# A change to a kernel

A Trainium2 kernel in Tile. Each change is traced through the code before it is run; then its result is given, and at the end why.

## The inputs

From the reference program:

~~~python
D_MODEL = 1024
BATCH = 1
SEQ = 512
DEPTH = 1
N_HEADS = 8
HEAD_DIM = 64
V_DIM = 2 * HEAD_DIM
QK_WIDTH = N_HEADS * 2 * HEAD_DIM
ATTN_WIDTH = N_HEADS * V_DIM
LRU_WIDTH = D_MODEL
LRU_BLOCKS = 8
LRU_BLOCK = LRU_WIDTH // LRU_BLOCKS
CONV_WIDTH = 4
LRU_C = 8.0
D_FF = 4 * D_MODEL
N_BUCKETS = 32
MAX_DISTANCE = 128
Q_BLOCK = 128
EPS = 1e-6
IN_WIDTH = 3 * QK_WIDTH // 2 * 0 + QK_WIDTH + QK_WIDTH + ATTN_WIDTH + 2 * LRU_WIDTH + 2 * D_MODEL
kernel_name = 'hybrid_diffattn_rglru_gated_block'
_drawn_inputs = setup_inputs
def setup_inputs(seed: int = 0) -> dict:
    key = jax.random.key(seed)
    ks = jax.random.split(key, 24)
    f32 = jnp.float32
    nrm = lambda k, shape, scale: jax.random.normal(k, shape, f32) * scale
    gain = lambda k, shape: 1.0 + 0.05 * jax.random.normal(k, shape, f32)
    x = jax.random.normal(ks[0], (BATCH, SEQ, D_MODEL), f32)
    u = jax.random.uniform(ks[15], (DEPTH, LRU_WIDTH), f32, minval=0.9, maxval=0.999)
    a0 = u ** (1.0 / LRU_C)
    lru_lambda = jnp.log(a0) - jnp.log1p(-a0)
    return {
        'x': x,
        'norm_mix_g': gain(ks[1], (DEPTH, D_MODEL)),
        'w_in': nrm(ks[2], (DEPTH, D_MODEL, IN_WIDTH), D_MODEL ** -0.5),
        'q_norm_g': gain(ks[3], (DEPTH, HEAD_DIM)),
        'k_norm_g': gain(ks[4], (DEPTH, HEAD_DIM)),
        'lambda_q1': nrm(ks[5], (DEPTH, HEAD_DIM), 0.1),
        'lambda_k1': nrm(ks[6], (DEPTH, HEAD_DIM), 0.1),
        'lambda_q2': nrm(ks[7], (DEPTH, HEAD_DIM), 0.1),
        'lambda_k2': nrm(ks[8], (DEPTH, HEAD_DIM), 0.1),
        'subln_g': gain(ks[9], (DEPTH, V_DIM)),
        'conv_w': nrm(ks[10], (DEPTH, CONV_WIDTH, LRU_WIDTH), CONV_WIDTH ** -0.5),
        'conv_b': nrm(ks[11], (DEPTH, LRU_WIDTH), 0.02),
        'w_rg_a': nrm(ks[12], (DEPTH, LRU_BLOCKS, LRU_BLOCK, LRU_BLOCK), LRU_BLOCK ** -0.5),
        'b_rg_a': nrm(ks[13], (DEPTH, LRU_BLOCKS, LRU_BLOCK), 0.02),
        'w_rg_x': nrm(ks[14], (DEPTH, LRU_BLOCKS, LRU_BLOCK, LRU_BLOCK), LRU_BLOCK ** -0.5),
        'b_rg_x': nrm(ks[16], (DEPTH, LRU_BLOCKS, LRU_BLOCK), 0.02),
        'lru_lambda': lru_lambda,
        'w_proj_attn': nrm(ks[17], (DEPTH, ATTN_WIDTH, D_MODEL), ATTN_WIDTH ** -0.5),
        'w_proj_rnn': nrm(ks[18], (DEPTH, LRU_WIDTH, D_MODEL), LRU_WIDTH ** -0.5),
        'w_out': nrm(ks[19], (DEPTH, D_MODEL, D_MODEL), D_MODEL ** -0.5),
        'norm_mlp_g': gain(ks[20], (DEPTH, D_MODEL)),
        'w_up': nrm(ks[21], (DEPTH, D_MODEL, D_FF), D_MODEL ** -0.5),
        'w_down': nrm(ks[22], (DEPTH, D_FF, D_MODEL), D_FF ** -0.5),
        'rel_bias': nrm(ks[23], (N_BUCKETS, N_HEADS), 0.5),
    }
def setup_inputs(seed=0):
    import zlib
    import numpy as np
    out = dict(_drawn_inputs(seed))
    spreads = {}
    factors = {'k_norm_g': 2.701, 'lambda_q1': 64.0, 'lambda_k2': 3.396, 'b_rg_a': 64.0, 'b_rg_x': 39.255}
    for name, (base, spread) in spreads.items():
        noise = np.random.default_rng([zlib.crc32(name.encode()), seed]).standard_normal(out[name].shape)
        drawn = base * np.exp(spread * noise) if base else spread * noise
        out[name] = __import__('jax').numpy.asarray(drawn.astype(out[name].dtype))
    for name, factor in factors.items():
        out[name] = (out[name] * factor).astype(out[name].dtype)
    return out
~~~

## The kernel

This version passes the check below. Parts that the changes do not touch are left out, as marked.

~~~python
import math
from contextlib import ExitStack
import numpy as np
import concourse.bass as bass
import concourse.tile as tile
from concourse import mybir
from concourse.masks import make_identity
from concourse._compat import with_exitstack
F32 = mybir.dt.float32
F32R = mybir.dt.float32r
I32 = mybir.dt.int32
AF = mybir.ActivationFunctionType
# ... lines 13 to 15 left out
P = 128
S = 512
DM = 1024
NT = S // P
KT = DM // P
# ... lines 21 to 27 left out
C_CW, C_CB, C_BA, C_BX, C_LM, C_QG, C_KG, C_SG, C_G1, C_G2 = 0, 32, 40, 48, 56, 64, 65, 66, 67, 75
NSM = 83
@with_exitstack
def tile_block(ctx: ExitStack, tc: tile.TileContext, x, w_in, w_rga, w_rgx, w_pa, w_pr, w_o,
               w_up, w_dn, rel_bias, smalls, lamv, onehot, out):
    nc = tc.nc
    cp = ctx.enter_context(tc.tile_pool(name="cp", bufs=1))
    dp = ctx.enter_context(tc.tile_pool(name="dp", bufs=1, space=bass.MemoryType.DRAM))
    wp = ctx.enter_context(tc.tile_pool(name="wp", bufs=3))
    hp = ctx.enter_context(tc.tile_pool(name="hp", bufs=1))
    sm = ctx.enter_context(tc.tile_pool(name="sm", bufs=4))
    es_ps = ExitStack()
    def psum_pool(name):
        es_ps.close()
        return es_ps.enter_context(tc.tile_pool(name=name, bufs=1, space=bass.MemoryType.PSUM, reuse_waits="tile"))
# ... lines 43 to 51 left out
                ins = f(*a, **k)
                i = ins.ins if hasattr(ins, "ins") else ins
                if self.engine in last:
                    tc.add_manual_dep(i, last[self.engine], ORDER, reason="order")
                last[self.engine] = i.name
                return ins
            return go
    V, A, G, T = InOrder(nc.vector), InOrder(nc.scalar), InOrder(nc.gpsimd), nc.tensor
    def psum(tag):
        return pp.tile([P, 512], F32, tag=tag, name=tag, bufs=nb[tag])
    slots = [4]
# ... lines 63 to 69 stand in the diff
            return self
# ... lines 71 to 81 stand in the diff
            assert pool or slots[0] > 0
            slots[0] -= 0 if pool else 1
            self.fetch()
            n = len(self.units)
            raw, a = self.raw[n], self.reqs[n][1]
            hi, lo = ((pool or wp).tile([P, a, 1024 // a], F32R, tag=t, name=t, bufs=2 if pool else 4) for t in ("whi", "wlo"))
            A.copy(hi, raw)
            V.tensor_tensor(out=lo, in0=raw, in1=hi.bitcast(F32), op=ALU.subtract)
            self.raw[n] = None
            self.units.append((hi, lo))
            self.fetch()
        def pump(self):
            if slots[0] > 0 and len(self.units) < min(len(self.reqs), self.pos + self.ahead):
                self.cast()
        def get(self):
            if len(self.units) == self.pos:
                self.cast()
            self.pos += 1
            return self.units[self.pos - 1]
        def free(self):
            slots[0] += 1
    def mm3(o, l, r, first, last):
        T.matmul(o, l[0], r[0], start=first, stop=False)
        T.matmul(o, l[0], r[1], start=False, stop=False)
        T.matmul(o, l[1], r[0], start=False, stop=last)
    def split(hi, lo, src, scale=None):
        if scale is None:
            A.copy(hi, src)
            V.tensor_tensor(out=lo, in0=src, in1=hi.bitcast(F32), op=ALU.subtract)
        else:
            A.activation(hi, src, AF.Copy, scale=scale)
            V.scalar_tensor_tensor(out=lo, in0=src, scalar=scale, in1=hi.bitcast(F32), op0=ALU.mult, op1=ALU.subtract)
    def cols_proj(ws, acts, done, by_col=False, nu=2):
        kn = 4 * nu
        going.append(1)
        if by_col:
            us, ps = [ws.get() for _ in range(nu)], []
            for c in range(2):
                cs = slice(c * P, (c + 1) * P)
                ps.append(psum("acc"))
                for k in range(kn):
                    hi, lo = us[k // 4]
                    mm3(ps[c], (hi[:, k % 4, cs], lo[:, k % 4, cs]), acts(k), k == 0, k == kn - 1)
                    if k % 4 == 3:
                        if c == 1:
                            ws.free()
                        else:
                            ws.pump()
                        if c + k == kn:
                            done(ps)
# ... lines 132 to 135 left out
        for u in range(nu):
            hi, lo = ws.get()
            for k in range(4):
                kk = 4 * u + k
                r = acts(kk)
                for c in range(2):
                    cs = slice(c * P, (c + 1) * P)
                    mm3(ps[c], (hi[:, k, cs], lo[:, k, cs]), r, kk == 0, kk == kn - 1)
                if k == 3:
                    ws.free()
                if kk == kn - 1:
                    done(ps)
                    going.pop()
                ws.pump()
                yield 1.3
    def run(g):
        for _ in g:
            pass
    owed, going = [0.0], []
    def fill_in(filler, amount):
        owed[0] += amount
        while owed[0] > 0:
            got = next(filler, None)
            if got is None:
                owed[0] = 0.0
                break
# ... lines 162 to 168 left out
    G.memset(ones, 1.0)
    warm = cp.tile([P, 1], F32, name="warm")
    A.activation(warm, ones, AF.Tanh)
    mhalf = cp.tile([P, 16], F32, name="mhalf")
    G.memset(mhalf, -0.5)
    def rstd_of(dst, ss, n, width):
        t = sm.tile([P, width], F32, tag="ms", name="ms")
        V.tensor_scalar(out=t, in0=ss, scalar1=1.0 / n, scalar2=EPS, op0=ALU.mult, op1=ALU.add)
        G.tensor_tensor(out=dst, in0=t, in1=mhalf[:, :width], op=ALU.pow)
    hT = hp.tile([P, 2, KT, S], F32R, tag="hT", name="hT")
    hT = [hT[:, j] for j in range(2)]
    smt = cp.tile([P, NSM], F32, name="smt")
# ... lines 181 to 185 left out
    def tok_proj(bank, ws, t):
# ... lines 187 to 192 left out
        wa.pump()
# ... lines 194 to 198 left out
            wa.cols(w_in, o + 256 * j)
    wa.cols(w_in, OGA + 768)
    for j in range(4):
        wa.cols(w_in, OGR + 256 * j)
    for j in range(4):
        wa.cols(w_pa, 256 * j)
    wb = Weights(1, 1)
    for j in range(4):
        wb.cols(w_in, OX + 256 * j).cols(w_in, OG + 256 * j)
    for j in range(4):
        wb.cols(w_pr, 256 * j)
# ... lines 210 to 217 stand in the diff
    def weight_sums():
# ... lines 219 to 236 stand in the diff
        ws_owed[0] += amount
        while ws_owed[0] >= 1.0:
            ws_owed[0] -= 1.0
            next(ws_gen, None)
    R, aT, mT = [None] * KT, [None] * NH, [None] * KT
    tgr, tga = [None] * KT, [None] * KT
    es_act = ExitStack()
    actp = es_act.enter_context(tc.tile_pool(name="actp", bufs=16, side="right", reuse_waits="tile"))
    def unit(name, dt=F32R):
        return actp.tile([P, 2, S], dt, tag="unit", name=name)
    def gate_out(dst, j, ps, rb=None):
        u = unit("gate", F32)
        for c in range(2):
            src = ps[c]
            if rb is not None:
                src = u[:, c, :]
                V.tensor_tensor(out=src, in0=ps[c], in1=rb, op=ALU.mult)
            A.activation(u[:, c, :], src, AF.Tanh, scale=0.5)
            dst[2 * j + c] = u[:, c, :]
    with tc.tile_pool(name="p1", bufs=1) as p1:
        on = p1.tile([P, P], F32, name="on")
        G.memset(on, 1.0)
# ... lines 259 to 261 left out
        for n in range(16):
            T.matmul(pw[:, :256], zero[:, :P], zero, start=True, stop=True)
        ssq = p1.tile([P, S], F32, name="ssq")
        xT = p1.tile([P, KT, S], F32, name="xT")
        hu = [p1.tile([P, KT, S], F32R, name=f"hu{z}", tag=f"hu{z}") for z in range(2)]
        raws = [[(wp if u else p1).tile([P, 4, 256], F32, name="wraw", tag="wraw", bufs=2) for u in range(2)] for z in range(2)]
        pieces = ((0, 1), (1, 2), (2, 4), (4, 6), (6, 8))
        for k0, k1 in pieces:
            nc.sync.dma_start(xT[:, k0:k1, :], x[k0 * P:k1 * P, :].rearrange("(k p) s -> p k s", p=P))
            if k0 == 0:
                nc.sync.dma_start(smt, smalls)
            for z in range(2):
                c0 = 256 * (k0 % 4)
                nc.sync.dma_start(raws[z][k0 // 4][:, k0 % 4:(k1 - 1) % 4 + 1, :],
                                  w_in[k0 // 4, OGA // 256 + z][:, c0:c0 + 256 * (k1 - k0)].rearrange("p (k c) -> p k c", c=256))
        wa.fetch()
        ws = [[[wp.tile([P, 4, 256], F32R, tag=t, name=t, bufs=4) for t in ("whi", "wlo")] for u in range(2)] for z in range(2)]
        ps = [[psum("at"), psum("at")] for z in range(2)]
        for k0, k1 in pieces:
            u, kk = k0 // 4, slice(k0 % 4, (k1 - 1) % 4 + 1)
            for k in range(k0, k1):
                split(hu[0][:, k, :], hu[1][:, k, :], xT[:, k, :], smt[:, C_G1 + k:C_G1 + k + 1])
                if k == k0:
                    for z in range(2):
                        split(ws[z][u][0][:, kk, :], ws[z][u][1][:, kk, :], raws[z][u][:, kk, :])
            for k in range(k0, k1):
                sq = ssq if k == 0 else p1.tile([P, S], F32, tag="sq", name="sq", bufs=2)
                A.activation(sq, xT[:, k, :], AF.Square)
                if k:
                    V.tensor_tensor(out=ssq, in0=ssq, in1=sq, op=ALU.add)
# ... lines 292 to 299 left out
        slots[0] = 2
        wa.cast()
        pr = psum("at")
        for t in range(NT):
            T.matmul(pr[:, t:t + 1], ssq[:, t * P:(t + 1) * P], ones, start=True, stop=True)
        rs = sm.tile([P, NT], F32, tag="rs4", name="rs4")
        rstd_of(rs, pr[:, :NT], DM, NT)
        dg = p1.tile([P, S], F32, name="dg", tag="sq", bufs=2)
        for t in range(NT):
            A.activation(dg[:, t * P:(t + 1) * P], ident, AF.Copy, scale=rs[:, t:t + 1])
        two(6)
        wa.cast()
        rb = p1.tile([P, S], F32, name="rb")
        gu = cols_proj(wa, lambda k: (hu[0][:, k, :], hu[1][:, k, :]), lambda ps: gate_out(tga, 2, ps, rb))
        pb = psum("acc")
        T.matmul(pb, on, dg, start=True, stop=True)
        V.tensor_copy(rb, pb)
        two(7)
        slots[0] += 2
        for k in range(KT + 1):
            if k < KT:
                V.tensor_tensor(out=xT[:, k, :], in0=xT[:, k, :], in1=rb, op=ALU.mult)
            if k > 0:
                split(hT[0][:, k - 1, :], hT[1][:, k - 1, :], xT[:, k - 1, :], smt[:, C_G1 + k - 1:C_G1 + k])
                next(gu)
        wa.pump()
# ... lines 326 to 328 left out
    V.tensor_scalar(out=qg, in0=smt[:, C_QG:C_QG + 1], scalar1=0.125, scalar2=None, op0=ALU.mult)
    kg = smt[:, C_KG:C_KG + 1]
    sg = cp.tile([P, 1], F32, name="sg")
    V.tensor_scalar(out=sg, in0=smt[:, C_SG:C_SG + 1], scalar1=1.0 - LAMBDA_INIT, scalar2=None, op0=ALU.mult)
    hb = cp.tile([P, 16], F32, name="hb")
    V.tensor_scalar(out=hb, in0=smt[:, C_BA:C_BA + 16], scalar1=0.5, scalar2=None, op0=ALU.mult)
    lneg = cp.tile([P, 1], F32, name="lneg")
    sp = cp.tile([P, 2, KT], F32, name="sp")
    tdram = dp.tile([NH, TW], F32, name="tdram")
    trep = [dp.tile([1, P * TW], F32, name=f"trep{h}", tag=f"trep{h}") for h in range(NH)]
    rdram = dp.tile([NH, S], F32, name="rdram")
    es_at = ExitStack()
    wk = es_at.enter_context(tc.tile_pool(name="wk", bufs=1, reuse_waits="tile"))
    toep = [wk.tile([P, S], F32, tag=f"toep{h}", name=f"toep{h}") for h in range(NH)]
    PT = []
    for half in range(2):
        PT.append([wk.tile([P, 2 + 2 * half, 256], F32R, name=f"pt{half}{z}", tag=f"pt{half}{z}") for z in range(2)])
        for z in range(2):
            G.memset(PT[half][z][:, 1 + 2 * half, 0:P].bitcast(F32), 0.0)
    def work(name):
        return wk.tile([P, S], F32, tag="pe", name=name, bufs=5)
    def bias_table():
        parts = ((0, 512), (512, 128))
        ohs = []
        for c0, n in parts:
            o = work("oh")
            nc.sync.dma_start(o[:64, :n], onehot[:, c0:c0 + n])
            ohs.append(o)
        rb = sm.tile([64, 32], F32, name="rbt", tag="rbt", bufs=1)
        G.memset(rb, 0.0)
        G.memset(rb[32:33, :], MASKED)
        nc.sync.dma_start(rb[0:NBUCKET, 0:NH], rel_bias)
        yield
        for (c0, n), o in zip(parts, ohs):
            ps = psum("at")
            T.matmul(ps[:32, :n], rb, o[:64, :n], start=True, stop=True)
            tb = work("tb")
            V.tensor_copy(tb[:32, :n], ps[:32, :n])
            nc.sync.dma_start(tdram[:, c0:c0 + n], tb[:NH, :n])
        yield
        for h in range(NH):
            nc.sync.dma_start(trep[h].rearrange("o (r y) -> o r y", r=P),
                              tdram[h:h + 1, :].rearrange("h (o y) -> h o y", o=1).broadcast_to([1, P, TW]))
            yield
            t0 = trep[h][0:1, :]
            nc.sync.dma_start(toep[h], bass.AP(tensor=t0.tensor, offset=t0.offset + 127, ap=[[TW - 1, P], [1, S]]))
    def lam_diff(lt):
        lv = lt[:, :256].rearrange("p (a b c) -> p a b c", a=2, b=2)
        pv = lt[:, 256:384].rearrange("p (a c) -> p a c", a=2)
        V.tensor_tensor(out=pv, in0=lv[:, :, 0, :], in1=lv[:, :, 1, :], op=ALU.mult)
        t2 = lambda n: sm.tile([P, 2], F32, name=n, tag=n, bufs=1)
        ls, le = t2("ls"), t2("le")
        V.tensor_reduce(out=ls, in_=pv, axis=AX.X, op=ALU.add)
        A.activation(le, ls, AF.Exp)
        V.scalar_tensor_tensor(out=lneg, in0=le[:, 1:2], scalar=-LAMBDA_INIT, in1=le[:, 0:1], op0=ALU.add, op1=ALU.subtract)
    def softplus():
        lam = smt[:, C_LM:C_LM + KT]
        t8 = lambda n: sm.tile([P, KT], F32, name=n, tag=n, bufs=1)
        ab, e, den, s, s2, po, tmp, mx = (t8(n) for n in ("ab", "e", "den", "s", "s2", "po", "tmp", "mxl"))
        V.tensor_scalar(out=mx, in0=lam, scalar1=-1.0, scalar2=0.0, op0=ALU.mult, op1=ALU.max)
        V.memset(po, 1.0 / 17.0)
        A.activation(ab, lam, AF.Abs)
        A.activation(e, ab, AF.Exp, scale=-1.0)
        yield
        V.tensor_scalar(out=den, in0=e, scalar1=2.0, scalar2=None, op0=ALU.add)
# ... lines 394 to 396 left out
        V.tensor_tensor(out=s, in0=e, in1=tmp, op=ALU.mult)
        yield
        V.tensor_tensor(out=s2, in0=s, in1=s, op=ALU.mult)
# ... lines 400 to 405 left out
        V.tensor_tensor(out=tmp, in0=po, in1=s, op=ALU.mult)
        yield
        V.scalar_tensor_tensor(out=den, in0=tmp, scalar=2.0, in1=mx, op0=ALU.mult, op1=ALU.add)
        yield
        V.tensor_scalar(out=sp[:, 0, :], in0=den, scalar1=-4.0, scalar2=None, op0=ALU.mult)
        V.tensor_scalar(out=sp[:, 1, :], in0=den, scalar1=2.0, scalar2=None, op0=ALU.mult)
        yield
    def qkv_pair(j, qk, v):
# ... lines 414 to 432 left out
        def turn(qi, qn, gsc, hh):
            ps = psum("at")
            for t in range(NT):
                c0 = 256 * (t % 2) + P * hh
                T.transpose(out=ps[:, t * P:(t + 1) * P], in_=qn[t // 2][:, c0:c0 + P], identity=ident)
# ... lines 438 to 443 left out
        for o, qi, gsc in ((OQ, 0, qg), (OK_, 1, kg), (OV, None, None)):
            for t, cost in enumerate(proj(o, banks[o])):
                half.append(None)
# ... lines 447 to 449 left out
                if t % 2 == 1:
# ... lines 451 to 453 left out
                    else:
                        vt = wk.tile([P, 2, 2, 256], F32R, tag="v", name="v", bufs=4)
                        split(vt[:, 0], vt[:, 1], b.rearrange("p (t c) -> p t c", t=2))
                        v.append(vt)
                if pend and t >= 2:
                    turn(*pend.pop(0))
                    cost += 0.45
                yield cost
# ... lines 462 to 467 left out
    def attention(fills, qks, vs, pads):
# ... lines 469 to 471 left out
        def logits(s):
# ... lines 473 to 477 left out
            for a, (x0, y0) in enumerate(((0, 0), (0, 1), (1, 0))):
                for c in range(2):
                    r = slice(64 * c, 64 * c + 64)
                    T.matmul(lg[c][:, :N], qT[r, x0, i * P:(i + 1) * P], kT[r, y0, :N], start=a == 0, stop=a == 2)
            st[s] = lg
        def soft_a(s):
# ... lines 484 to 487 left out
            pe = [work("pe") for _ in range(2)]
            for c in range(2):
                V.tensor_tensor_reduce(out=pe[c][:, :n], in0=lg[c][:, :n], in1=toep[h][:, 384 - P * i:512], scale=1.0,
                                       scalar=-3e38, op0=ALU.add, op1=ALU.max, accum_out=mx[:, c:c + 1])
            nm = sm.tile([P, 2], F32, tag="nm", name="nm")
            V.tensor_scalar(out=nm, in0=mx, scalar1=-1.0, scalar2=None, op0=ALU.mult)
            sums = sm.tile([P, 2], F32, tag="sums", name="sums")
            for c in range(2):
                A.activation(pe[c][:, :n], pe[c][:, :n], AF.Exp, bias=nm[:, c:c + 1], accum_out=sums[:, c:c + 1])
            st[s] = pe, sums
        def soft_b(s):
# ... lines 499 to 501 left out
            V.reciprocal(rc, sums)
            r2 = sm.tile([P, 1], F32, tag="r2", name="r2")
            V.tensor_scalar(out=r2, in0=rc[:, 1:2], scalar1=lneg, scalar2=None, op0=ALU.mult)
            V.tensor_scalar(out=pe[0][:, :n], in0=pe[0][:, :n], scalar1=rc[:, 0:1], scalar2=None, op0=ALU.mult)
            V.scalar_tensor_tensor(out=pe[0][:, :n], in0=pe[1][:, :n], scalar=r2, in1=pe[0][:, :n], op0=ALU.mult, op1=ALU.add)
            st[s] = pe[0]
        def turn(s):
            i = s % NT
            tp = psum("at")
            for b in range(i + 1):
                T.transpose(out=tp[:, b * P:(b + 1) * P], in_=st[s][:, b * P:(b + 1) * P], identity=ident)
# ... lines 513 to 528 left out
        def post_a(h):
            o = st["av", h]
            of = wk.tile([P, S], F32, tag="of", name="of", bufs=2)
            sq = wk.tile([P, S], F32, tag="osq", name="osq")
            A.copy(of, o)
            A.activation(sq, o, AF.Square)
            st["of", h] = of, sq
        def post_b(h):
            of, sq = st["of", h]
            ps = psum("at")
            for t in range(NT):
                T.matmul(ps[:, t:t + 1], sq[:, t * P:(t + 1) * P], ones, start=True, stop=True)
            rs = sm.tile([P, NT], F32, tag="rs4", name="rs4")
            rstd_of(rs, ps[:, :NT], P, NT)
            G.dma_start(rdram[h, :].rearrange("(p t) -> p t", p=P), rs)
        def post_c(h):
            rb_ = wk.tile([P, S], F32, tag="osq", name="rb")
            G.dma_start(rb_, rdram[h:h + 1, :].broadcast_to([P, S]))
            st["rb", h] = rb_
        def post_d(h):
            of = st["of", h][0]
            ov = of.rearrange("e (t p) -> e p t", t=NT)
            V.tensor_tensor(out=ov, in0=ov, in1=st["rb", h].rearrange("e (p t) -> e p t", t=NT), op=ALU.mult)
            aT[h] = unit("aT")
            split(aT[h][:, 0, :], aT[h][:, 1, :], of, sg)
        acts = {}
        def at(step, f, *a):
            acts.setdefault(step, []).append((f, a))
# ... lines 557 to 570 left out
        for step in sorted(acts):
            j = step // (2 * NT)
            if step >= 37:
                wb.pump()
            if step == 30:
                wa.ahead = wa.raws = 1
            if step == 36:
                wb.fetch()
            if step % (2 * NT) == 0 and j < NH // 2:
                run(fills[j])
                owed[0] = 0.0
            while step == NT * NH + 6 and going:
                next(ga)
            for f, a in sorted(acts[step], key=lambda z: order.index(z[0])):
# ... lines 585 to 591 stand in the diff
        def w2(name, dt=F32, bufs=2):
            return rp.tile([P, S], dt, tag=name, name=name, bufs=bufs)
        graw = rp.tile([P, 2, 2, P], F32, tag="graw", name="graw")
        for z, wsrc in enumerate((w_rga, w_rgx)):
            nc.sync.dma_start(graw[:, z], wsrc[2 * j:2 * j + 2].rearrange("n e f -> e n f"))
        gw = [rp.tile([P, 2, 2, P], F32R, tag=f"gw{z}", name=f"gw{z}") for z in range(2)]
        c1 = math.sqrt(2.0 / math.pi)
        d = [dict() for _ in range(2)]
        both = range(2)
        cw = lambda tap, c: smt[:, C_CW + 8 * tap + 2 * j + c:C_CW + 8 * tap + 2 * j + c + 1]
        def conv(px):
            def head():
                split(gw[0], gw[1], graw)
                for c in both:
                    t = 2 * j + c
                    d[c]["xc"] = w2("xc")
                    A.activation(d[c]["xc"], px[c], AF.Identity, scale=cw(3, c), bias=smt[:, C_CB + t:C_CB + t + 1])
            def tap(n):
                sh = 3 - n
                for c in both:
                    xc = d[c]["xc"]
                    V.scalar_tensor_tensor(out=xc[:, sh:], in0=px[c][:, :S - sh], scalar=cw(n, c), in1=xc[:, sh:], op0=ALU.mult, op1=ALU.add)
            def tail():
                for c in both:
                    d[c]["x2"] = w2("xh", F32R), w2("xl", F32R)
                    split(*d[c]["x2"], d[c]["xc"])
            return [head] + [lambda n=n: tap(n) for n in range(3)] + [tail]
        def gelu(pg):
            def a():
                for c in both:
                    d[c]["q"] = w2("q")
                    A.activation(d[c]["q"], pg[c], AF.Square)
                for c in both:
                    V.tensor_scalar(out=d[c]["q"], in0=d[c]["q"], scalar1=0.044715 * c1, scalar2=c1, op0=ALU.mult, op1=ALU.add)
            def b():
                for c in both:
                    V.tensor_tensor(out=d[c]["q"], in0=pg[c], in1=d[c]["q"], op=ALU.mult)
                for c in both:
                    A.activation(d[c]["q"], d[c]["q"], AF.Tanh)
            def e():
                for c in both:
                    V.scalar_tensor_tensor(out=d[c]["q"], in0=d[c]["q"], scalar=1.0, in1=pg[c], op0=ALU.add, op1=ALU.mult)
            return [a, b, e]
        def gates():
            for c in both:
                t = 2 * j + c
                th = []
                for z in range(2):
                    ps = psum("at")
                    mm3(ps, (gw[0][:, z, c, :], gw[1][:, z, c, :]), d[c]["x2"], True, True)
                    tt = w2(f"tt{z}")
                    A.activation(tt, ps, AF.Tanh, scale=0.5, bias=hb[:, 8 * z + t:8 * z + t + 1])
                    th.append(tt)
                d[c]["th"] = th
                ae = d[c]["ae"] = w2("ae")
                A.activation(ae, th[0], AF.Exp, scale=sp[:, 0, t:t + 1], bias=sp[:, 0, t:t + 1])
                A.activation(th[0], th[0], AF.Tanh, scale=sp[:, 1, t:t + 1], bias=sp[:, 1, t:t + 1])
        def lru():
            def a():
                for c in both:
                    w, ae = d[c]["th"][0], d[c]["ae"]
                    V.scalar_tensor_tensor(out=w, in0=ae, scalar=1.0, in1=w, op0=ALU.add, op1=ALU.mult)
            def b():
                for c in both:
                    w, ae = d[c]["th"][0], d[c]["ae"]
                    V.scalar_tensor_tensor(out=ae, in0=w, scalar=2.0, in1=w, op0=ALU.subtract, op1=ALU.mult)
                for c in both:
                    A.activation(d[c]["ae"], d[c]["ae"], AF.Sqrt, scale=-0.25)
            def e():
                for c in both:
                    V.scalar_tensor_tensor(out=d[c]["th"][1], in0=d[c]["th"][1], scalar=1.0, in1=d[c]["xc"], op0=ALU.add, op1=ALU.mult)
            def f():
                for c in both:
                    w = d[c]["th"][0]
                    A.activation(w, w, AF.Identity, scale=-1.0, bias=ones)
            def g():
                for c in both:
                    V.tensor_tensor(out=d[c]["th"][1], in0=d[c]["th"][1], in1=d[c]["ae"], op=ALU.mult)
            def h():
                for c in both:
                    V.tensor_tensor_scan(out=d[c]["ae"], data0=d[c]["th"][0], data1=d[c]["th"][1], initial=0.0, op0=ALU.mult, op1=ALU.add)
            def i():
                for c in both:
                    V.scalar_tensor_tensor(out=d[c]["q"], in0=d[c]["q"], scalar=0.5, in1=d[c]["ae"], op0=ALU.mult, op1=ALU.mult)
            def k():
                for c in both:
                    t = 2 * j + c
                    R[t] = rp.tile([P, 2, S], F32R, tag="R", name="R", bufs=8)
# ... lines 680 to 682 left out
    def gate(dst, js):
        for j in js:
            yield from cols_proj(wa, h_act, lambda ps: gate_out(dst, j, ps), nb["at"] == 5)
    def y_attn():
        for j in range(4):
            def done(ps, j=j):
                for c in range(2):
                    d = tga[2 * j + c]
                    V.scalar_tensor_tensor(out=d, in0=d, scalar=1.0, in1=ps[c], op0=ALU.add, op1=ALU.mult)
            yield from cols_proj(wa, lambda k: (aT[k][:, 0, :], aT[k][:, 1, :]), done)
    def y_rnn(mh):
        for j in range(4):
            def done(ps, j=j):
                for c in range(2):
                    t = 2 * j + c
                    m = tgr[t]
                    V.scalar_tensor_tensor(out=m, in0=m, scalar=1.0, in1=ps[c], op0=ALU.add, op1=ALU.mult)
                    V.tensor_tensor(out=m, in0=m, in1=tga[t], op=ALU.add)
                    mT[t] = mh[0][:, t, :], mh[1][:, t, :]
                    split(mT[t][0], mT[t][1], m, 0.5)
            yield from cols_proj(wb, lambda k: (R[k][:, 0, :], R[k][:, 1, :]), done)
# ... lines 704 to 707 left out
    nc.sync.dma_start(lt[:, :256].rearrange("p (a b c) -> p a b c", a=2, b=2),
                      lamv.rearrange("(o a b c) -> o a b c", o=1, a=2, b=2).broadcast_to([P, 2, 2, 64]))
    spg = softplus()
    qks, vs = [{} for _ in range(4)], [[] for _ in range(4)]
    attention([qkv_pair(j, qks[j], vs[j]) for j in range(4)] + [ga], qks, vs, [3.6] * 4 + [2.8])
    while going:
        next(ga)
    wb.pump()
    es_at.close()
    pp = psum_pool("ppb")
    nb = {"acc": 6, "at": 2}
    with tc.tile_pool(name="rp", bufs=1, reuse_waits="tile") as rp:
        fill = chain(ga, y_attn())
# ... lines 721 to 727 stand in the diff
                spare[0] -= 1
                side.pop(0)()
            spare[0] = min(spare[0], 1)
        keep = []
        pend = None
        for j in range(4):
            conv, gelu, gates, lru = rnn_chunk(j, rp)
            for n, cost in enumerate(cols_proj(wb, h_act, keep.append)):
                if pend and n == 2:
                    pend[0]()
                    side.extend(pend[1]())
                    pend = None
                tick(cost)
            side[:0] = conv(keep.pop())
            for cost in cols_proj(wb, h_act, keep.append):
                tick(cost)
            side.extend(gelu(keep.pop()))
            pend = gates, lru
        tick(2.6)
        pend[0]()
        side.extend(pend[1]())
        wa.ahead = 2
        while side:
            tick(4.0)
        run(fill)
        wb.ahead, wb.raws = 3, 2
# ... lines 754 to 760 stand in the diff
    fin = ctx.enter_context(tc.tile_pool(name="fin", bufs=1, reuse_waits="tile"))
    x2 = fin.tile([P, KT, S], F32, name="x2")
    for k in range(0, KT, 2):
# ... lines 764 to 770 stand in the diff
    ssq = scratch[:, 1, :]
    RAW, SUM = slice(0, 3), slice(3, 7)
    FORM = {"M1": 0, "M4": 1, "M2": 2, "M7": 3, "M5": 4, "M6": 5, "M3": 6}
    def hi_part(dst, src):
        A.copy(dst[:, 0], src)
# ... lines 776 to 800 stand in the diff
            for c in range(2):
                t = 2 * j + c
                sq = ssq if t == 0 else scratch[:, 2 + t % 2, :]
                A.activation(sq, x2[:, t, :], AF.Square)
                if t:
# ... lines 806 to 811 stand in the diff
            v = DU.index((kind, ch, 0))
            every = range(4)
            if kind == "down" or ch == 0:
# ... lines 815 to 829 stand in the diff
        while freed[0] < len(ops) and ops[freed[0]] in finished:
            freed[0] += 1
            wb.free()
    clk, due = [0.0], []
    def later(us, f):
        due.append((clk[0] + us, f))
    def tick(us):
        clk[0] += us
        for d in sorted(due, key=lambda d: d[0]):
            if d[0] <= clk[0]:
                due.remove(d)
                d[1]()
# ... lines 842 to 882 stand in the diff
                later(w[4 + 2 * k], lambda o=o, i=i: lo_part(o, i))
    def relu2(f):
        A.activation(f, f, AF.Relu)
        A.activation(f, f, AF.Square)
    def down_out(v, p, X, Y, Z):
        ch, m = DU[v][1:]
        part = lambda c, h: x2[:, 4 * m + 2 * c:4 * m + 2 * c + 2, 256 * h:256 * h + 256]
        for q, ps, c, h, op in (("M1", Y, 0, 0, ALU.add), ("M2", X, 0, 0, ALU.add), ("M6", Y, 1, 0, None), ("M5", Z, 1, 1, ALU.add),
                                ("M7", Y, 1, 1, None), ("M3", Z, 1, 0, ALU.add), ("M4", Y, 0, 1, ALU.add)):
            if q == p:
                o = part(c, h)
                if op is None:
                    V.tensor_tensor(out=o, in0=o, in1=ps, op=ALU.subtract)
                else:
                    V.tensor_tensor(out=o, in0=ps, in1=o, op=op)
                if ch == 3 and p in ("M2", "M7", "M3", "M4"):
                    s = slice(256 * h, 256 * h + 256)
                    V.tensor_tensor(out=o, in0=o, in1=r2[:, s].rearrange("p (o s) -> p o s", o=1).broadcast_to([P, 2, 256]), op=ALU.mult)
                    t = 4 * m + 2 * c
                    nc.sync.dma_start(out[t * P:(t + 2) * P, s].rearrange("(u p) s -> p u s", p=P), o)
    def norm2():
        s2 = fin.tile([P, 2, S], F32R, tag="fs", name="s2")
        split(s2[:, 0], s2[:, 1], ssq)
# ... lines 906 to 924 stand in the diff
    for s, (v, p, pairs) in enumerate(steps):
        kind, ch, m = DU[v]
        if v not in banks:
            banks[v] = [psum("acc") for _ in range(3)]
# ... lines 929 to 940 stand in the diff
        for u in range(2):
            for n, i in enumerate(pairs):
                a = src[i // 2]
                for e, (l, r) in enumerate(((hi, 0), (hi, 1), (lo, 0))):
                    T.matmul(b[:, 256 * u:256 * u + 256], l[:, i, P * u:P * u + P], a[:, r, f, i % 2],
                             start=p in ("M1", "M2", "M5") and k == n == u == e == 0, stop=k + n == 3 and e == 2, skip_group_check=True)
        if seen[v, p] == 4:
            finish((v, p))
            (up_out if kind == "up" else down_out)(v, p, two(X), two(Y), two(Z))
        tick(STEP * len(pairs) / 4)
        if s == 9:
            norm2()
        prep(0.4)
# ... lines 954 to 964 left out
def kernel(**inputs):
# ... lines 966 to 976 left out
    ins = dict(x=g["x"][0].T, w_in=tiled(g["w_in"][0]), w_rga=g["w_rg_a"][0], w_rgx=g["w_rg_x"][0], w_pa=tiled(g["w_proj_attn"][0]),
# ... lines 978 to 981 left out
    for name, a in ins.items():
        a = np.ascontiguousarray(a)
        arrays[f"in_{name}_dram"] = a
        args.append(nc.dram_tensor(f"in_{name}_dram", a.shape, mybir.dt.from_np(a.dtype), kind="ExternalInput").ap())
    args.append(nc.dram_tensor("out_0_dram", (DM, S), F32, kind="ExternalOutput").ap())
# ... lines 987 to 989 left out
    return r.results[0]["out_0_dram"].T.reshape(1, S, DM)
~~~

## The check

Each version is built for the chip and then run in the instruction-level simulator with its race detector on. The run must end, and the outputs must be finite and agree with the reference within bounds. A version can fail by a data race, a semaphore race, a deadlock, NaN or inf, wrong values, a read of memory that it has not written, or a refusal by the build. The simulator fills memory that was never written with NaN and refuses most reads of bytes that still belong to an earlier tile. Tile gives a tile its slot at its first write; tiles of one tag take their slots in the order in which the code first writes them, while other ready work may be reordered; a deadlock over slots is found when the kernel is built.

## Change 1, to the kernel above

~~~diff
--- before.py
+++ after.py
@@ -63,7 +63,7 @@
     class Weights:
         def __init__(self, ahead, raws):
             self.reqs, self.raw, self.units = [], [], []
-            self.pos, self.done, self.ahead, self.raws, self.extra = 0, 0, ahead, raws, None
+            self.pos, self.done, self.ahead, self.raws = 0, 0, ahead, raws
         def cols(self, w, c0, k0=0, n=KT):
             for k0 in range(k0, k0 + n, 4):
                 self.reqs.append((w[k0 // 4, c0 // 256], 4))
@@ -71,11 +71,7 @@
         def fetch(self):
             while len(self.raw) < min(len(self.reqs), len(self.units) + self.raws):
                 src, a = self.reqs[len(self.raw)]
-                n = len(self.raw)
-                if self.extra is None or n % 3 < 2:
-                    raw = wp.tile([P, a, 1024 // a], F32, tag="wraw", name="wraw", bufs=2)
-                else:
-                    raw = self.extra.tile([P, a, 1024 // a], F32, tag="wrax", name="wraw")
+                raw = wp.tile([P, a, 1024 // a], F32, tag="wraw", name="wraw", bufs=2)
                 nc.sync.dma_start(raw, src.rearrange("p (k c) -> p k c", k=a))
                 self.raw.append(raw)
         def cast(self, pool=None):
@@ -210,8 +206,8 @@
     for j in range(4):
         wb.cols(w_o, 256 * j)
     DU = [(kind, ch, m) for ch in range(4) for kind in ("up", "down") for m in range(2)]
-    sums13 = [dp.tile([2, P, 1024], F32, name=f"ta{v}", tag=f"ta{v}") for v in range(16)]
-    sums42 = [dp.tile([2, P, 1024], F32, name=f"tb{v}", tag=f"tb{v}") for v in range(16)]
+    UP = [v for v in range(16) if DU[v][0] == "up"]
+    sums13, sums42 = ({v: dp.tile([2, P, 1024], F32, name=f"t{z}{v}", tag=f"t{z}{v}") for v in UP} for z in "ab")
     def blocks(v):
         kind, ch, m = DU[v]
         return (w_up if kind == "up" else w_dn)[2 * ch + m].rearrange("a b p c -> (a b) p c")
@@ -219,18 +215,18 @@
         def init(v):
             A.dma_start(sums13[v], blocks(v)[0:4:3])
             A.dma_start(sums42[v], blocks(v)[2:4])
-        init(0)
-        for n in range(18):
-            if n + 1 < 16:
-                init(n + 1)
-            if n < 16:
-                G.dma_start(sums13[n], blocks(n)[1:2].broadcast_to([2, P, 1024]), accum_op=ALU.add, max_dma_last_dim=8192)
+        init(UP[0])
+        for n in range(10):
+            if n + 1 < 8:
+                init(UP[n + 1])
+            if n < 8:
+                G.dma_start(sums13[UP[n]], blocks(UP[n])[1:2].broadcast_to([2, P, 1024]), accum_op=ALU.add, max_dma_last_dim=8192)
                 yield
-            if 0 <= n - 1 < 16:
-                G.dma_start(sums42[n - 1][1], sums13[n - 1][0], accum_op=ALU.add, max_dma_last_dim=8192)
+            if 0 <= n - 1 < 8:
+                G.dma_start(sums42[UP[n - 1]][1], sums13[UP[n - 1]][0], accum_op=ALU.add, max_dma_last_dim=8192)
                 yield
             if 0 <= n - 2:
-                G.dma_start(sums42[n - 2][0], sums42[n - 2][1], accum_op=ALU.add, max_dma_last_dim=8192)
+                G.dma_start(sums42[UP[n - 2]][0], sums42[UP[n - 2]][1], accum_op=ALU.add, max_dma_last_dim=8192)
                 yield
     ws_gen, ws_owed = weight_sums(), [0.0]
     def prep(amount):
@@ -585,7 +581,7 @@
                 f(*a)
             next(bt, None)
             next(spg, None)
-            prep(0.75)
+            prep(0.5)
             if step < NT * NH + 6:
                 fill_in(fills[min(j + 1, NH // 2)], pads[min(j, NH // 2)])
     def rnn_chunk(j, rp):
@@ -721,7 +717,7 @@
         side = []
         spare = [0]
         def tick(cost):
-            prep(0.16 * cost)
+            prep(0.08 * cost)
             fill_in(fill, cost * 0.35)
             spare[0] += 1
             while side and spare[0] > 0:
@@ -754,7 +750,7 @@
         mh = hp.tile([P, 2, KT, S], F32R, tag="hT", name="mT")
         mh = [mh[:, j] for j in range(2)]
         for _ in y_rnn(mh):
-            prep(0.21)
+            prep(0.15)
     es_act.close()
     pp = psum_pool("ppc")
     nb = {"acc": 8}
@@ -764,7 +760,6 @@
         nc.sync.dma_start(x2[:, k:k + 2, :], x[k * P:(k + 2) * P, :].rearrange("(k p) s -> p k s", p=P))
     onesr = fin.tile([P, P], F32R, name="onesr")
     r2 = fin.tile([P, S], F32, name="r2")
-    msq = fin.tile([P, S], F32, name="msq")
     scratch = fin.tile([P, 6, S], F32, tag="us", name="scratch")
     V.memset(scratch[:, 0, :P], 1.0)
     V.tensor_copy(onesr, scratch[:, 0, :P])
@@ -776,25 +771,33 @@
     def lo_part(dst, src):
         V.tensor_tensor(out=dst[:, 1], in0=src, in1=dst[:, 0].bitcast(F32), op=ALU.subtract)
     def act_sums(f, fs):
-        V.tensor_tensor(out=fs[:, 0:2], in0=f[:, 0:2], in1=f[:, 1:3], op=ALU.subtract)
-        V.tensor_tensor(out=fs[:, 2], in0=fs[:, 1], in1=f[:, 0], op=ALU.subtract)
-        V.tensor_tensor(out=fs[:, 3], in0=f[:, 3], in1=fs[:, 2], op=ALU.add)
+        V.tensor_tensor(out=fs[:, 1], in0=f[1], in1=f[2], op=ALU.subtract)
+        V.tensor_tensor(out=fs[:, 0], in0=f[0], in1=f[1], op=ALU.subtract)
+        V.tensor_tensor(out=fs[:, 2], in0=fs[:, 1], in1=f[0], op=ALU.subtract)
+        V.tensor_tensor(out=fs[:, 3], in0=f[3], in1=fs[:, 2], op=ALU.add)
+    def form_tile():
+        return (fin.tile([P, 2, 256], F32, tag="f0", name="f0", bufs=2), fin.tile([P, 3, 2, 256], F32, tag="fa", name="fa"))
     h2s = [fin.tile([P, 2, 7, 2, 256], F32R, tag=f"h2s{j}", name=f"h2s{j}") for j in range(2)]
     owing = []
     def merged(j):
         def done(ps):
-            f = fin.tile([P, 4, 2, 256], F32, tag="fa", name="h2f", bufs=2)[:, :, 0, :]
+            f0, f1 = form_tile()
             d = h2s[j // 2][:, :, :, j % 2, :]
+            f = f0[:, 0, :], f1[:, 0, 0, :], f1[:, 1, 0, :], f1[:, 2, 0, :]
             for c in range(2):
                 t = 2 * j + c
                 V.tensor_tensor(out=x2[:, t, :], in0=ps[c], in1=x2[:, t, :], op=ALU.add)
-                dst = f[:, 0:2] if c == 0 else f[:, 3:1:-1]
-                A.activation(dst, x2[:, t, :].rearrange("p (h s) -> p h s", h=2), AF.Copy, scale=smt[:, C_G2 + t:C_G2 + t + 1])
+                g2 = smt[:, C_G2 + t:C_G2 + t + 1]
+                if c == 0:
+                    for h in range(2):
+                        A.activation(f[h], x2[:, t, 256 * h:256 * h + 256], AF.Copy, scale=g2)
+                else:
+                    A.activation(f1[:, 2:0:-1, 0, :], x2[:, t, :].rearrange("p (h s) -> p h s", h=2), AF.Copy, scale=g2)
             fs = fin.tile([P, 4, 2, 256], F32, tag="fs", name="h2fs")[:, :, 0, :]
-            for src, dst in ((f[:, 0:4:2], d[:, :, 0:2]), (f[:, 3:4], d[:, :, 2:3])):
+            for src, dst in ((f[0], d[:, :, 0]), (f1[:, 1:3, 0, :], d[:, :, 1:3])):
                 hi_part(dst, src)
             act_sums(f, fs)
-            for src, dst in ((f[:, 0:4:2], d[:, :, 0:2]), (f[:, 3:4], d[:, :, 2:3])):
+            for src, dst in ((f[0], d[:, :, 0]), (f1[:, 1:3, 0, :], d[:, :, 1:3])):
                 lo_part(dst, src)
             hi_part(d[:, :, SUM], fs)
             lo_part(d[:, :, SUM], fs)
@@ -806,6 +809,7 @@
                     owing.append(lambda sq=sq: V.tensor_tensor(out=ssq, in0=ssq, in1=sq, op=ALU.add))
         return cols_proj(wb, lambda k: mT[k], done)
     TAIL = ("M6", "M5", "M7", "M3", "M4")
+    ORD = {"up": ("M1", "M2", "M6", "M5", "M7", "M3", "M4"), "down": ("M1", "M5", "M6", "M2", "M7", "M3", "M4")}
     steps = []
     for ch in range(4):
         for kind in ("up", "down"):
@@ -815,15 +819,82 @@
                 g, r = (range(2), range(2, 4)) if kind == "down" else (range(3), range(3, 4))
                 steps += [(v, "M1", g), (v, "M2", g), (v, "M5", g), (v + 1, "M1", g), (v, "M1", r), (v, "M2", r), (v + 1, "M1", r)]
                 steps += [(v, p, r if p == "M5" else every) for p in TAIL]
-                steps += [(v + 1, p, every) for p in ("M2",) + TAIL]
+                steps += [(v + 1, p, every) for p in ORD[kind][1:]]
             else:
-                steps += [(u, p, every) for u in (v, v + 1) for p in ("M1", "M2") + TAIL]
+                steps += [(u, p, every) for u in (v, v + 1) for p in ORD[kind]]
     ops = list(dict.fromkeys((v, p) for v, p, _ in steps))
     number = {o: n for n, o in enumerate(ops)}
-    base = len(wb.reqs)
+    loads, need = [], []
     for v, p in ops:
-        b = blocks(v)
-        wb.reqs.append(({"M1": b[0], "M2": b[2], "M3": b[3], "M5": sums13[v][0], "M7": sums13[v][1], "M6": sums42[v][1], "M4": sums42[v][0]}[p], 4))
+        up, b = DU[v][0] == "up", blocks(v)
+        if up:
+            need.append(len(loads) + 1)
+            loads.append((v, p, {"M1": b[0], "M2": b[2], "M3": b[3], "M5": sums13[v][0], "M7": sums13[v][1], "M6": sums42[v][1], "M4": sums42[v][0]}[p]))
+        else:
+            for q, n in (("M1", 0), ("T", 1), ("M3", 3), ("M2", 2)):
+                if p == "M1":
+                    loads.append((v, q, b[n]))
+            need.append(None)
+    raw, dead, units = {}, set(), []
+    n_load, n_free = [0], [0]
+    EARLY = 3
+    def load():
+        while n_load[0] < len(loads) and n_load[0] < n_free[0] + 5:
+            n = n_load[0]
+            if n < EARLY or len(wb.raw) == len(wb.reqs):
+                v, p, src = loads[n]
+                t = fin.tile([P, 4, 256], F32, tag="rx", name="raw", bufs=3) if n % 5 < 3 else wp.tile([P, 4, 256], F32, tag="wraw", name="raw", bufs=2)
+                nc.sync.dma_start(t, src.rearrange("p (k c) -> p k c", k=4))
+                raw[v, p] = t
+                n_load[0] += 1
+            else:
+                break
+    def drop(v, p):
+        dead.add((v, p))
+        while n_free[0] < n_load[0] and loads[n_free[0]][:2] in dead:
+            n_free[0] += 1
+    def mcast():
+        n = len(units)
+        v, p = ops[n]
+        load()
+        up = DU[v][0] == "up"
+        slots[0] -= 1
+        def plus(x, y):
+            V.tensor_tensor(out=raw[v, x], in0=raw[v, x], in1=raw[v, y], op=ALU.add)
+        if not up:
+            if p == "M5":
+                plus("M1", "T")
+            elif p == "M6":
+                plus("M1", "M3")
+            elif p == "M7":
+                plus("T", "M3")
+        src = raw[v, p if up else {"M5": "M1", "M6": "M1", "M7": "T", "M4": "M2"}.get(p, p)]
+        hi, lo = (wp.tile([P, 4, 256], F32R, tag=t, name=t, bufs=4) for t in ("whi", "wlo"))
+        A.copy(hi, src)
+        V.tensor_tensor(out=lo, in0=src, in1=hi.bitcast(F32), op=ALU.subtract)
+        units.append((hi, lo))
+        if up:
+            drop(v, p)
+        else:
+            done = {q for w, q in ops[:n + 1] if w == v}
+            if p in ("M2", "M6") and {"M2", "M6"} <= done:
+                plus("M2", "M1")
+                drop(v, "M1")
+            elif p == "M7":
+                drop(v, "T")
+            elif p == "M3":
+                drop(v, "M3")
+            elif p == "M4":
+                drop(v, "M2")
+        load()
+    def can_cast():
+        n = len(units)
+        if n >= len(ops) or slots[0] <= 0:
+            return False
+        load()
+        v, p = ops[n]
+        want = (p,) if DU[v][0] == "up" else {"M1": ("M1",), "M2": ("M2",), "M5": ("M1", "T"), "M6": ("M1", "M3"), "M7": ("T", "M3"), "M3": ("M3",), "M4": ("M2",)}[p]
+        return all((v, q) in raw for q in want)
     finished, freed = set(), [0]
     def finish(o):
         finished.add(o)
@@ -842,41 +913,44 @@
     two = lambda b: b.rearrange("p (u s) -> p u s", u=2)
     us, acts = [None, None], {}
     STEP = 2.83
-    WHEN = ((1.1 * STEP, 2.1 * STEP, 1.1 * STEP, 2.1 * STEP, 3.1 * STEP, 3.1 * STEP, 4.1 * STEP),
+    WHEN = ((0.5 * STEP, 1.2 * STEP, 1.1 * STEP, 2.1 * STEP, 3.1 * STEP, 3.1 * STEP, 4.1 * STEP),
             (0.0, STEP + 0.1, 0.0, STEP + 0.1, STEP + 1.5, STEP + 0.1, STEP + 3.0))
     def up_out(v, p, X, Y, Z):
         m = DU[v][2]
         if p == "M1":
-            acts[v] = fin.tile([P, 4, 2, 256], F32, tag="fa", name="fa", bufs=2)
+            acts[v] = [fin.tile([P, 2, 256], F32, tag="f0", name="f0", bufs=2), None]
             us[m] = hp.tile([P, 2, 7, 2, 256], F32R, tag="hT", name="us0") if m == 0 else fin.tile([P, 2, 7, 2, 256], F32R, tag="us", name="us1")
-        f, d = acts[v], us[m]
+        elif acts[v][1] is None:
+            acts[v][1] = fin.tile([P, 3, 2, 256], F32, tag="fa", name="fa")
+        f0, f1 = acts[v]
+        d = us[m]
         if p == "M1":
-            A.copy(f[:, 0], Y)
+            A.copy(f0, Y)
         elif p == "M2":
-            V.tensor_tensor(out=f[:, 0], in0=X, in1=f[:, 0], op=ALU.add)
-            later(1.1 * STEP, lambda: relu2(f[:, 0]))
-            later(1.1 * STEP, lambda: hi_part(d[:, :, 0], f[:, 0]))
-            later(2.1 * STEP, lambda: lo_part(d[:, :, 0], f[:, 0]))
+            V.tensor_tensor(out=f0, in0=X, in1=f0, op=ALU.add)
+            later(1.1 * STEP, lambda: relu2(f0))
+            later(1.1 * STEP, lambda: hi_part(d[:, :, 0], f0))
+            later(2.1 * STEP, lambda: lo_part(d[:, :, 0], f0))
         elif p == "M6":
-            A.copy(f[:, 3], Y)
+            A.copy(f1[:, 2], Y)
         elif p == "M5":
-            A.copy(f[:, 2], Z)
+            A.copy(f1[:, 1], Z)
         elif p == "M7":
-            V.tensor_tensor(out=f[:, 2], in0=f[:, 2], in1=Y, op=ALU.subtract)
+            V.tensor_tensor(out=f1[:, 1], in0=f1[:, 1], in1=Y, op=ALU.subtract)
         elif p == "M3":
-            V.tensor_tensor(out=f[:, 3], in0=Z, in1=f[:, 3], op=ALU.subtract)
+            V.tensor_tensor(out=f1[:, 2], in0=Z, in1=f1[:, 2], op=ALU.subtract)
             if m == 1:
-                later(0.0, lambda: relu2(f[:, 2:4]))
+                later(0.0, lambda: relu2(f1[:, 1:3]))
         elif p == "M4":
-            A.activation(f[:, 1], Y, AF.Relu)
-            A.activation(f[:, 1], f[:, 1], AF.Square)
+            A.activation(f1[:, 0], Y, AF.Relu)
+            A.activation(f1[:, 0], f1[:, 0], AF.Square)
             if m == 0:
-                relu2(f[:, 2:4])
+                relu2(f1[:, 1:3])
             fs = fin.tile([P, 4, 2, 256], F32, tag="fs", name="fs")
             w = WHEN[m]
-            later(w[0], lambda: hi_part(d[:, :, 1:3], f[:, 2:4]))
-            later(w[1], lambda: lo_part(d[:, :, 1:3], f[:, 2:4]))
-            later(w[2], lambda: act_sums(f, fs))
+            later(w[0], lambda: hi_part(d[:, :, 1:3], f1[:, 1:3]))
+            later(w[1], lambda: lo_part(d[:, :, 1:3], f1[:, 1:3]))
+            later(w[2], lambda: act_sums((f0, f1[:, 0], f1[:, 1], f1[:, 2]), fs))
             for k in range(2):
                 i, o = fs[:, 2 * k:2 * k + 2], d[:, :, 3 + 2 * k:5 + 2 * k]
                 later(w[3 + 2 * k], lambda o=o, i=i: hi_part(o, i))
@@ -906,19 +980,21 @@
         ps = psum("acc")
         T.matmul(ps, onesr, s2[:, 0], start=True, stop=False)
         T.matmul(ps, onesr, s2[:, 1], start=False, stop=True)
-        m = msq
+        m = r2
         V.tensor_scalar(out=m, in0=ps, scalar1=1.0 / DM, scalar2=EPS, op0=ALU.mult, op1=ALU.add)
-        later(2.0, lambda: V.reciprocal(r2, m))
+        later(32.0, lambda: V.reciprocal(r2, m))
         for t in range(KT):
-            later(6.0 + 2.0 * t, lambda t=t: V.tensor_tensor(out=x2[:, t, :], in0=x2[:, t, :], in1=m, op=ALU.mult))
+            later(2.0 + 2.5 * t, lambda t=t: V.tensor_tensor(out=x2[:, t, :], in0=x2[:, t, :], in1=m, op=ALU.mult))
     for j in range(4):
         if j == 2:
             wb.raws = 2
         for n, _ in enumerate(merged(j)):
-            prep(0.3)
+            prep(0.15)
+            load()
             while owing and n == 1:
                 owing.pop(0)()
-    wb.raws, wb.ahead, wb.extra = 3, 4, fin
+            if j == 3 and len(wb.units) == len(wb.reqs) and can_cast():
+                mcast()
     while owing:
         owing.pop(0)()
     seen, banks = {}, {}
@@ -929,12 +1005,13 @@
         X, Y, Z = banks[v]
         b = {"M2": X, "M5": Z, "M3": Z}.get(p, Y)
         src = h2s if kind == "up" else us
-        wb.pos = number[v, p] + base
-        while len(wb.units) <= wb.pos:
-            wb.cast()
-        wb.pump()
-        wb.pump()
-        hi, lo = wb.units[wb.pos]
+        for _ in range(2):
+            if can_cast() and len(units) < number[v, p] + 4:
+                mcast()
+        while len(units) <= number[v, p]:
+            assert can_cast()
+            mcast()
+        hi, lo = units[number[v, p]]
         f = FORM[p]
         k = seen.get((v, p), 0)
         seen[v, p] = k + len(pairs)
~~~

### Trace

1. Hunks in order.
 - `Weights` loses `extra`; every raw uses tag `wraw` (wp, 2 slots).
 - `sums13`/`sums42` exist only for the eight `UP` entries; `weight_sums` runs n = 0..9.
 - `prep` rates fall to 0.5, 0.08 and 0.15.
 - `msq` goes; `r2` takes its role.
 - `fa` (4x2x256, 2 slots) becomes `f0` (2x256, 2 slots) plus `fa` (3x2x256, 1 slot); `act_sums` and `merged` are reindexed.
 - `ORD`, `loads`, `load`, `drop`, `mcast`, `can_cast` and tag `rx` (3 slots) are new; down sums are made on VectorE.
 - `WHEN[0]`, `up_out`, `norm2` times, the merged loop and unit lookup in the main loop change.

2. Space in fin. Before: `fa` 2 x 8192, `wrax` 4096, `msq` 2048, together 22528 bytes. After: `f0` 2 x 2048, `fa` 6144, `rx` 3 x 4096, together 22528. The sum is unchanged, so it closes.

3. `weight_sums`. n=0 inits UP[1] and adds into `sums13[0]`; n=1 adds UP[1] and then `sums42[0][1]`; n=2 reaches `sums42[0][0]`; n=9 finishes UP[7] through `0 <= n - 2`. There are 24 yields. Are they all issued before the loads? About 38 attention steps give 19. The rnn ticks cover 8 projections of 8 yields at 1.3, so 83 x 0.08 = 6.6. y_rnn adds 32 x 0.15 = 4.8. The total is near 30, before `merged` starts; the earliest sum load (`loads[2]`, `sums13[0][0]`) comes in `merged`. No down entry of `sums13` is read, since the `else` branch takes `b[n]`.

4. Down weight values. The old sums were M5 = b0+b1, M7 = b1+b3, M6 = b0+b1+b3, M4 = b0+b1+b2+b3.
 First down of a pair casts M1, M2, M5, (v+1) M1, M6, M7, M3, M4. M1 casts b0; M2 casts b2; M5 makes M1 = b0+b1; M6 makes M1 = b0+b1+b3, then `{"M2", "M6"} <= done` makes M2 = all four; M7 makes T = b1+b3; M3 is an untouched b3; M4 casts M2.
 Second down casts M1, M5, M6, M2, M7, M3, M4. At M2 the cast reads b2 before `plus("M2", "M1")`, and gives the same seven values. Correct.

5. Does the new order upset PSUM? Y takes M1, M6, M7, M4 in that order in both lists; Z takes M5 then M3; X takes M2 only. Starts sit on M1, M2, M5, the first use of each bank. The u=0 start clears the bank's bits, as the Trainium skill's PSUM page states, and u=1 then overwrites its own columns. For ch 3, the r2 multiply follows M2 (after M1 on c0,h0), M7 (after M5), M3 (after M6) and M4. Each part is complete by then.

6. Raw ring. Index n goes to rx when n%5 < 3, else wraw, so n and n-5 share a slot. The guard `n_load[0] < n_free[0] + 5` means n-5 is dead. With a down pair at L: M1, T, M3, M2 are L..L+3 and (v+1) M1 is L+4. All preceding up loads are dropped at their casts, so n_free = L and all five load; M2 and (v+1) M1 are available. M6 drops M1, giving n_free L+1 and loading L+5 (T of v+1); M7, M3, M4 free the next three. The second down finds T, M3, M2 at L+5..L+7, and the next up M1 at L+8 needs n_free L+4, met at M4. `assert can_cast()` has its raws.

7. wraw at the handover. Loads 0..2 use rx only; loads 3 and 4 wait for `len(wb.raw) == len(wb.reqs)`, when up to two wb raws may be uncast in the two wraw slots. Is this a cycle? Load 3's DMA waits for the casts of those raws. Their own DMAs were issued earlier under the same tag; the casts are on ScalarE and VectorE and need whi/wlo slots freed by matmuls over earlier units. No later SP transfer feeds them: the x2 loads stand before. SP stalls, but nothing loops back.

8. Unit slots. Four exist. Step 3 (v+1 M1) needs units 0..3 live, and wb's are all freed after `merged(3)`. `mcast` in j == 3 runs only with `slots[0] > 0` and no wb cast left. For later pairs, everything before v M1 is finished, so `freed` returns four. M6, the fifth unit, comes after M1, M2 and (v+1) M1 reach 4, with M1 and M2 freed in order. The assert holds.

9. `merged` reindexing. c=0 writes halves to f[0], f[1]; c=1 writes through `2:0:-1`, h0 to f1[2] = f[3] and h1 to f1[1] = f[2], matching `3:1:-1`. Forms 0, 1, 2 receive f[0], f[2], f[3], as before. `act_sums` computes f1-f2, f0-f1, then fs1-f0, then f3+fs2: the same values. Shapes are [P,256] and [P,2,256] on both sides.

10. One slot of `fa`. Suspicion: is v's `fa` read by work emitted after v+1's first write, which would hold the slot in a cycle? M4(v) at clock T queues reads at 0.5, 1.1 and 1.2 STEP. In ch 0 the next steps are M2(v+1) and M6(v+1). The tick of M4 reaches T+STEP and fires 0.5; the tick of M2 reaches T+2 STEP and fires 1.1 and 1.2. Only then does M6 do `A.copy(f1[:, 2], Y)`, the first write; the M2 call merely names the tile. In later chunks M1 lies between too. For m=1 the last read, STEP+0.1, fires in the first down step. Every read is emitted first. `f0` has two slots for v and v+1, enough.

11. `fs`. norm2's `s2` is written at s=9; act_sums(v0) follows M4 at step 11. Its reads end 4.1 STEP after M4, before the next M4 seven ops on. Readers of forms: `relu2` precedes hi_part at 0.5 STEP, and us[1] forms 1..6 are written by 1.5 STEP after M4's start, ahead of the r steps at 3 STEP.

12. norm2 with `m = r2`. At s=9 the clock is 6 STEP = 17.0. The x2 multiplies fall at 19.0 to 36.5, the reciprocal at 49.0. The first down_out comes after 14 ops, 39.6, so every x2 tile is scaled before a down result is added. The reciprocal follows the last reader of m, and r2 is read in ch 3 only, far later. In-place with equal addresses is elementwise.

13. Engines and operands: the new adds are SBUF fp32 tensor_tensor at partition 0, legal and in one quadrant. No engine writes a narrow dtype to PSUM, and DMAs touch only SBUF and DRAM.

14. Forecast. No value, slot order or space sum breaks. The riskiest new access is the single `fa` slot rewritten at M6(v+1), closed by the two ticks that fire `w[1]` = 1.2 STEP beforehand; next is the wraw handover, where load 3 waits only on casts already fed. A pass is expected.

Verdict before the run: it passes the check (chance of passing: 85 in 100).

### Result

The version passed the check.

## Why change 1 passed

A near version deadlocked:

~~~text
DeadlockException: Deadlock detected!
Tile raw_5923 (needed by I-5924, InstDMACopy from kernel.py::847) is waiting for a slot of tag 'wraw' of pool 'wp' (bufs=2); all of that tag's slots are held by raw_5777, raw_5783.
Tile fa_5877 (needed by I-5878, InstTensorCopy from kernel.py::52) is waiting for a slot of tag 'fa' (without tag= or offset=, a tile's tag is its name) of pool 'fin' (bufs=1); all of that tag's slots are held by fa_5676.
Tile raw_5889 (needed by I-5890, InstDMACopy from kernel.py::847) is waiting for a slot of tag 'rx' of pool 'fin' (bufs=3); all of that tag's slots are held by raw_5738, raw_5815, raw_5851.
[cut]
~~~

From that version to this one:

~~~diff
--- before.py
+++ after.py
@@ -810,5 +810,5 @@
         return cols_proj(wb, lambda k: mT[k], done)
     TAIL = ("M6", "M5", "M7", "M3", "M4")
-    ORD = ("M1", "M5", "M6", "M2", "M7", "M3", "M4")
+    ORD = {"up": ("M1", "M2", "M6", "M5", "M7", "M3", "M4"), "down": ("M1", "M5", "M6", "M2", "M7", "M3", "M4")}
     steps = []
     for ch in range(4):
@@ -820,7 +820,7 @@
                 steps += [(v, "M1", g), (v, "M2", g), (v, "M5", g), (v + 1, "M1", g), (v, "M1", r), (v, "M2", r), (v + 1, "M1", r)]
                 steps += [(v, p, r if p == "M5" else every) for p in TAIL]
-                steps += [(v + 1, p, every) for p in ORD[1:]]
+                steps += [(v + 1, p, every) for p in ORD[kind][1:]]
             else:
-                steps += [(u, p, every) for u in (v, v + 1) for p in ORD]
+                steps += [(u, p, every) for u in (v, v + 1) for p in ORD[kind]]
     ops = list(dict.fromkeys((v, p) for v, p, _ in steps))
     number = {o: n for n, o in enumerate(ops)}
@@ -914,5 +914,5 @@
     us, acts = [None, None], {}
     STEP = 2.83
-    WHEN = ((1.1 * STEP, 2.1 * STEP, 1.1 * STEP, 2.1 * STEP, 3.1 * STEP, 3.1 * STEP, 4.1 * STEP),
+    WHEN = ((0.5 * STEP, 1.2 * STEP, 1.1 * STEP, 2.1 * STEP, 3.1 * STEP, 3.1 * STEP, 4.1 * STEP),
             (0.0, STEP + 0.1, 0.0, STEP + 0.1, STEP + 1.5, STEP + 0.1, STEP + 3.0))
     def up_out(v, p, X, Y, Z):
~~~

The easiest place to break is the single slot of tag `fa`. Tile gives v+1 the slot at its first write, and all reads of v's tile must be able to finish before that. ScalarE and VectorE work is chained in emission order through `InOrder`, so a read on ScalarE emitted after that write can never run first.

With `ORD["up"]`, M2 follows M4 of v in chunk 0. It only names the tile; `A.copy(f1[:, 2], Y)` at M6 is the first write. The two ticks before it reach 2 STEP, past the reads at 0.5, 1.1 and 1.2 STEP.

The near version put M5 directly after M4 in chunk 0. One tick had reached 1 STEP, so `hi_part` and `act_sums` at 1.1 STEP were not yet emitted. `A.copy(f1[:, 1], Z)` then waited for a slot whose reader, `A.copy` in `hi_part`, stood behind it on ScalarE. The message shows `fa_5877`, needed by an `InstTensorCopy`, waiting on `fa_5676`; that this is the M5 copy in chunk 0 is likely, since no line names it. The `wraw` and `rx` waits are likely consequences.

The slot rule is in the check's text; the chain is in the code. Either edit alone is not run.

On a chip. No chip run of this version is shown, and a pass in the simulator leaves that open.

The trace in hindsight. The forecast was right. Step 10 decided it: it counted both ticks before M6 and found every `fa` read emitted.

Step 11 is false in two places. "before the next M4 seven ops on": in chunk 0 the M4 of v+1 is six steps on (M2, M6, M5, M7, M3, M4), still beyond 4.1 STEP. "us[1] forms 1..6 are written by 1.5 STEP": the last `lo_part` is at `STEP + 3.0` = 5.83, about 2.06 STEP, still before the r steps at 3 STEP.

Step 3's 38 attention steps rest partly on left-out lines. The pass settles the handover in step 7 and the `assert can_cast()` in steps 6 and 8.

To carry over. When a tile tag drops to one slot and its readers are emitted by a delayed queue, count the ticks between the last use's scheduling and the next tile's first write, in every step order, the special first chunk included; a reader emitted behind that write on the same ordered engine is a deadlock.
